# A change to a kernel

A Trainium2 kernel in Tile. Each change is traced through the code before it is run; then its result is given, and at the end why.

## The inputs

From the reference program:

~~~python
D_MODEL = 1024
BATCH = 1
SEQ = 512
DEPTH = 2
N_MIXERS = 2
SSM_GROUP = 16
SSM_GROUPS = D_MODEL // SSM_GROUP
SSM_STATE = 64
CONV_WIDTH = 3
FFN_HIDDEN = ((8 * D_MODEL + 3 * 256 - 1) // (3 * 256)) * 256
N_SSM_LAYERS = (DEPTH + 1) // 2
N_CONV_LAYERS = DEPTH // 2
RMS_EPS = 1e-6
DT_MIN = 1e-3
DT_MAX = 1e-1
kernel_name = "hybrid_s5_shortconv_adaln"
_drawn_inputs = setup_inputs
def setup_inputs(seed: int = 0) -> dict:
    key = jax.random.key(seed)
    ks = jax.random.split(key, 24)
    D, G, P, H, F = D_MODEL, SSM_GROUPS, SSM_STATE, SSM_GROUP, FFN_HIDDEN
    nrm = jax.random.normal
    x = nrm(ks[0], (BATCH, SEQ, D), jnp.float32)
    c = nrm(ks[1], (BATCH, D), jnp.float32)
    norm1_g = 1.0 + 0.02 * nrm(ks[2], (DEPTH, D), jnp.float32)
    norm2_g = 1.0 + 0.02 * nrm(ks[3], (DEPTH, D), jnp.float32)
    w_ada = 0.5 * D ** -0.5 * nrm(ks[4], (DEPTH, D, 6 * D), jnp.float32)
    b_ada = 0.01 * nrm(ks[5], (DEPTH, 6 * D), jnp.float32)
    n_idx = jnp.arange(P, dtype=jnp.float32)
    ssm_a_re = -0.5 + 0.01 * nrm(ks[6], (N_SSM_LAYERS, G, P), jnp.float32)
    ssm_a_im = math.pi * n_idx + 0.01 * nrm(ks[7], (N_SSM_LAYERS, G, P), jnp.float32)
    ssm_log_step = jax.random.uniform(ks[8], (N_SSM_LAYERS, G), jnp.float32,
                                      math.log(DT_MIN), math.log(DT_MAX))
    ssm_b_re = (2 * H) ** -0.5 * nrm(ks[9], (N_SSM_LAYERS, G, P, H), jnp.float32)
    ssm_b_im = (2 * H) ** -0.5 * nrm(ks[10], (N_SSM_LAYERS, G, P, H), jnp.float32)
    ssm_c_re = (2 * P) ** -0.5 * nrm(ks[11], (N_SSM_LAYERS, G, H, P), jnp.float32)
    ssm_c_im = (2 * P) ** -0.5 * nrm(ks[12], (N_SSM_LAYERS, G, H, P), jnp.float32)
    ssm_d = nrm(ks[13], (N_SSM_LAYERS, D), jnp.float32)
    ssm_w_out = D ** -0.5 * nrm(ks[14], (N_SSM_LAYERS, D, 2 * D), jnp.float32)
    conv_w_in = D ** -0.5 * nrm(ks[15], (N_CONV_LAYERS, D, 3 * D), jnp.float32)
    conv_w = CONV_WIDTH ** -0.5 * nrm(ks[16], (N_CONV_LAYERS, CONV_WIDTH, D), jnp.float32)
    conv_w_out = D ** -0.5 * nrm(ks[17], (N_CONV_LAYERS, D, D), jnp.float32)
    w_ffn_in = D ** -0.5 * nrm(ks[18], (DEPTH, D, 2 * F), jnp.float32)
    w_ffn_out = F ** -0.5 * nrm(ks[19], (DEPTH, F, D), jnp.float32)
    final_g = 1.0 + 0.02 * nrm(ks[20], (D,), jnp.float32)
    return {"x": x, "c": c, "norm1_g": norm1_g, "norm2_g": norm2_g,
            "w_ada": w_ada, "b_ada": b_ada,
            "ssm_a_re": ssm_a_re, "ssm_a_im": ssm_a_im, "ssm_log_step": ssm_log_step,
            "ssm_b_re": ssm_b_re, "ssm_b_im": ssm_b_im,
            "ssm_c_re": ssm_c_re, "ssm_c_im": ssm_c_im,
            "ssm_d": ssm_d, "ssm_w_out": ssm_w_out,
            "conv_w_in": conv_w_in, "conv_w": conv_w, "conv_w_out": conv_w_out,
            "w_ffn_in": w_ffn_in, "w_ffn_out": w_ffn_out, "final_g": final_g}
def setup_inputs(seed=0):
    import zlib
    import numpy as np
    out = dict(_drawn_inputs(seed))
    spreads = {}
    factors = {'norm1_g': 4.748,
     'norm2_g': 6.627,
     'b_ada': 3.072,
     'ssm_a_re': 64.0,
     'ssm_a_im': 51.432,
     'ssm_log_step': 58.864,
     'ssm_b_re': 64.0,
     'ssm_b_im': 64.0,
     'ssm_c_re': 64.0,
     'ssm_c_im': 64.0,
     'final_g': 8.783}
    for name, (base, spread) in spreads.items():
        noise = np.random.default_rng([zlib.crc32(name.encode()), seed]).standard_normal(out[name].shape)
        drawn = base * np.exp(spread * noise) if base else spread * noise
        out[name] = __import__('jax').numpy.asarray(drawn.astype(out[name].dtype))
    for name, factor in factors.items():
        out[name] = (out[name] * factor).astype(out[name].dtype)
    return out
~~~

## The kernel

This version passes the check below.

~~~python
import math
from contextlib import ExitStack
import concourse.bass as bass
import concourse.tile as tile
from concourse import mybir
from concourse._compat import with_exitstack
F32 = mybir.dt.float32
F32R = mybir.dt.float32r
I32 = mybir.dt.int32
AF = mybir.ActivationFunctionType
ALU = mybir.AluOpType
AX = mybir.AxisListType
PSUM = bass.MemoryType.PSUM
P = 128
D = 1024
T = 512
TH = T // 2
KD = D // P
F = 2816
FP = F // 256
CH = 8
NC = T // CH
EPS = 1e-6
MAGIC = 12582912.0
LOG2E = 1.4426950408889634
LN2_HI = 0.693359375
LN2_LO = -2.12194440054690583e-4
INV2PI = 0.15915494309189535
TWO_PI = (6.28125, 1.934051513671875e-3, 1.2556659146019570e-6)
PAIRS = D // 256
KB = [(0, 8), (8, 16), (16, 22)]
def f32(ap):
    return ap.bitcast(F32)
class Env:
    pass
def common(tc, ctx):
    nc = tc.nc
    e = Env()
    e.tc, e.nc = tc, nc
    e.V, e.A, e.G, e.PE, e.SP = nc.vector, nc.scalar, nc.gpsimd, nc.tensor, nc.sync
    e.cst = ctx.enter_context(tc.tile_pool(name="cst", bufs=1))
    e.wp = ctx.enter_context(tc.tile_pool(name="wp", bufs=5))
    e.bp = ctx.enter_context(tc.tile_pool(name="bp", bufs=6))
    e.pp = ctx.enter_context(tc.tile_pool(name="pp", bufs=8, space=PSUM))
    def ps(name):
        return e.pp.tile([P, 512], F32, tag="p", name=name)
    def big(name, dt=F32, pool=None):
        return (pool or e.bp).tile([P, 4096], dt, tag="big", name=name)
    def slot(shape, name, dt=F32):
        e.nslot += 1
        return e.wp.tile(shape, dt, tag=("hi", "lo")[e.nslot % 2], name=name)
    e.nslot = 0
    def tt(out, a, b, op, eng=None):
        (eng or e.V).tensor_tensor(out=out, in0=a, in1=b, op=op)
    e.ps, e.big, e.slot, e.tt = ps, big, slot, tt
    e.mul = lambda o, a, b, eng=None: tt(o, a, b, ALU.mult, eng)
    e.add = lambda o, a, b, eng=None: tt(o, a, b, ALU.add, eng)
    e.sub = lambda o, a, b, eng=None: tt(o, a, b, ALU.subtract, eng)
    e.stt = lambda o, a, s, b, op0, op1: e.V.scalar_tensor_tensor(out=o, in0=a, scalar=s, in1=b, op0=op0, op1=op1)
    e.ts = lambda o, a, s1, s2, op0, op1: e.V.tensor_scalar(out=o, in0=a, scalar1=s1, scalar2=s2, op0=op0, op1=op1)
    e.mm = lambda o, l, r, start, stop: e.PE.matmul(out=o, lhsT=l, rhs=r, start=start, stop=stop)
    e.tr = lambda o, i, idn: e.PE.transpose(out=o, in_=i, identity=idn)
    e.cp = lambda o, i: e.A.activation(out=o, in_=i, func=AF.Copy)
    e.vcp = lambda o, i: e.V.tensor_copy(out=o, in_=i)
    e.ident = e.cst.tile([P, P], F32, name="ident")
    e.ones1 = e.cst.tile([P, 2], F32, name="ones1")
    e.xT = e.cst.tile([P, KD, T], F32, name="xT")
    e.cvec = e.cst.tile([P, KD], F32, name="cvec")
    e.vec1 = e.cst.tile([P, 128], F32, name="vec1")
    e.vec2 = e.cst.tile([P, 40], F32, name="vec2")
    e.nst = e.cst.tile([P, 3, 8], F32, name="nst")
    return e
class Weights:
    RAW, BUF, EXTRA = 3, 5, 2
    def __init__(self, e):
        self.wx = None
        self.e, self.src, self.raw, self.t, self.nd, self.np, self.pos = e, [], {}, {}, 0, 0, 0
    def add(self, w, n0, k0, k1):
        self.src.append(w[k0 * P:k1 * P, n0:n0 + 256])
    def dma(self, i):
        while self.nd <= min(i, len(self.src) - 1):
            ap = self.src[self.nd]
            t = self.e.wp.tile([P, ap.shape[0] // P, 256], F32, tag="raw", bufs=self.RAW, name=f"wr{self.nd}")
            self.e.SP.dma_start(out=t, in_=ap.rearrange("(k p) n -> p k n", p=P))
            self.raw[self.nd] = t
            self.nd += 1
    def prep(self, i):
        e = self.e
        while self.np <= min(i, len(self.src) - 1):
            self.dma(self.np)
            r = self.raw.pop(self.np)
            pool = self.wx if self.wx and self.np % (self.BUF + self.EXTRA) < self.EXTRA else e.wp
            hi = pool.tile(list(r.shape), F32R, tag="hi", name=f"wh{self.np}")
            lo = pool.tile(list(r.shape), F32R, tag="lo", name=f"wl{self.np}")
            e.cp(hi, r)
            e.sub(lo, r, f32(hi))
            self.t[self.np] = (hi, lo)
            self.np += 1
            self.dma(self.np + self.RAW - 1)
    def get(self, n):
        self.prep(self.pos + self.BUF + (self.EXTRA if self.wx else 0) - 1)
        r = [self.t.pop(self.pos + i) for i in range(n)]
        self.pos += n
        return r
class Ada:
    def __init__(self, e, order):
        self.e = e
        self.todo = [(i, m, k) for i, m in order for k in range(KD)]
        self.buf, self.fin = None, []
    def step(self, n=1):
        e = self.e
        for _ in range(n):
            if self.fin:
                self.finish()
            if not self.todo:
                return
            i, m, k = self.todo.pop(0)
            if k == 0:
                self.buf = e.big(f"ada{i}{m}").rearrange("p (s n) -> p s n", s=4)
            acc, r = self.buf[:, 0], self.buf[:, 1 + k % 3]
            e.SP.dma_start(out=r, in_=e.w_ada[i, k * P:(k + 1) * P, m * D:(m + 1) * D])
            if k == 0:
                e.V.tensor_scalar_mul(out=acc, in0=r, scalar1=e.cvec[:, 0:1])
            else:
                e.stt(acc, r, e.cvec[:, k:k + 1], acc, ALU.mult, ALU.add)
            if k == KD - 1:
                self.fin.append((i, m, acc))
    def finish(self):
        e = self.e
        while self.fin:
            i, m, acc = self.fin.pop(0)
            ps = e.ps(f"adaps{i}{m}")
            for o in range(KD):
                e.mm(ps[:, o:o + 1], acc[:, o * P:(o + 1) * P], e.ones1[:, 0:1], True, True)
            v, b0 = e.mods[(i, m)], e.VB[(i, m)]
            e.add(v, ps[:, 0:KD], e.vec1[:, b0:b0 + KD])
            if m in (1, 4):
                g0 = e.VN1 if m == 1 else e.VN2[i]
                e.stt(v, v, 1.0, e.vec1[:, g0:g0 + KD], ALU.add, ALU.mult)
def rsqrt_small(e, n, src, scale):
    v, y, t = e.nst[:, 0, 0:n], e.nst[:, 1, 0:n], e.nst[:, 2, 0:n]
    e.ts(v, src, scale, EPS, ALU.mult, ALU.add)
    e.ts(y.bitcast(I32), v.bitcast(I32), -0.5, float(0x5F3759DF), ALU.mult, ALU.add)
    for _ in range(3):
        e.mul(t, y, y)
        e.stt(t, t, -0.5, v, ALU.mult, ALU.mult)
        e.stt(y, t, 1.5, y, ALU.add, ALU.mult)
    return y
@with_exitstack
def hybrid_trunk(ctx: ExitStack, tc, x, c, norm1_g, norm2_g, w_ada, b_ada,
                 ssm_a_re, ssm_a_im, ssm_log_step, ssm_b_re, ssm_b_im, ssm_c_re, ssm_c_im,
                 ssm_d, ssm_w_out, conv_w_in, conv_w, conv_w_out,
                 w_ffn_in, w_ffn_out, final_g, out):
    e = common(tc, ctx)
    nc = tc.nc
    V, A, PE, SP = e.V, e.A, e.PE, e.SP
    e.w_ada = w_ada
    e.args = dict(x=x, c=c, norm1_g=norm1_g, norm2_g=norm2_g, w_ada=w_ada, b_ada=b_ada, a_re=ssm_a_re[0],
                  a_im=ssm_a_im[0], ls=ssm_log_step[0], b=(ssm_b_re[0], ssm_b_im[0]), c_=(ssm_c_re[0], ssm_c_im[0]),
                  d=ssm_d[0], conv_w=conv_w, final_g=final_g)
    e.VB = {(0, 2): 0, (0, 3): 8, (0, 4): 16, (0, 5): 24}
    for m in range(6):
        e.VB[(1, m)] = 32 + 8 * m
    e.VN1, e.VN2, VCW = 80, (88, 96), 104
    e.mods = {k: e.cst.tile([P, KD], F32, name=f"mod{k[0]}{k[1]}") for k in e.VB}
    mods, xT = e.mods, e.xT
    ws = e.ws = Weights(e)
    ada = e.ada = Ada(e, [(0, 4), (0, 3), (0, 5), (1, 1), (1, 0), (1, 2), (1, 4), (1, 3), (1, 5)])
    NH = 2
    wo = ssm_w_out[0]
    for kh in range(2):
        for h in range(2):
            ws.add(wo, h * D, kh * 4, kh * 4 + 4)
    for o in range(1, PAIRS):
        for kh in range(2):
            for h in range(2):
                ws.add(wo, h * D + o * 256, kh * 4, kh * 4 + 4)
    def plan_ffn(i):
        for f in range(FP):
            for kh in range(2):
                for h in range(2):
                    ws.add(w_ffn_in[i], h * F + f * 256, kh * 4, kh * 4 + 4)
            for b, (k0, k1) in enumerate(KB):
                if out_at(b) == f:
                    for o in range(PAIRS):
                        ws.add(w_ffn_out[i], o * 256, k0, k0 + 4)
                        ws.add(w_ffn_out[i], o * 256, k0 + 4, k1)
    def out_at(b):
        return min(KB[b][1] // 2, FP - 1)
    plan_ffn(0)
    for o in range(PAIRS):
        for kh in range(2):
            for s in (1, 2):
                ws.add(conv_w_in[0], s * D + o * 256, kh * 4, kh * 4 + 4)
        for kh in range(2):
            ws.add(conv_w_in[0], o * 256, kh * 4, kh * 4 + 4)
    for o in range(PAIRS):
        for kh in range(2):
            ws.add(conv_w_out[0], o * 256, kh * 4, kh * 4 + 4)
    plan_ffn(1)
    SL = (slice(0, T), slice(0, TH), slice(TH, T))
    def width(s):
        return T if s == 0 else TH
    def acc3(ps, w, kk, n0, r, start, stop):
        wh, wl = w[0][:, kk, n0:n0 + P], w[1][:, kk, n0:n0 + P]
        e.mm(ps, wh, r[0], start, False)
        e.mm(ps, wl, r[0], False, False)
        e.mm(ps, wh, r[1], False, stop)
    def group(units, nk, rhs, s, tiles=None, kouter=False, hook=None, first=True, last=True):
        if tiles is None:
            tiles = [e.ps(f"o{j}") for j in range(2 * len(units))]
        outs = [t[:, 0:width(s)] for t in tiles]
        ks = [(u, kk) for u in range(len(units[0])) for kk in range(units[0][u][0].shape[1])]
        run = lambda j, i: acc3(outs[j], units[j // 2][ks[i][0]], ks[i][1], (j % 2) * P, rhs(i, s),
                                first and i == 0, last and i == len(ks) - 1)
        if kouter:
            for i in range(len(ks)):
                for j in range(len(tiles)):
                    run(j, i)
                if hook:
                    hook(i)
        else:
            for j in range(len(tiles)):
                for i in range(len(ks)):
                    run(j, i)
                if hook:
                    hook(j)
        return tiles
    def getu(npairs, nk, interleaved):
        t = ws.get(npairs * nk)
        if interleaved:
            return [[t[k * npairs + q] for k in range(nk)] for q in range(npairs)]
        return [[t[q * nk + k] for k in range(nk)] for q in range(npairs)]
    with tc.manual_schedule():
        ssm = Ssm(e)
        yT = ssm.run(group, getu)
        fp = ctx.enter_context(tc.tile_pool(name="fp", bufs=2))
        ws.wx = ctx.enter_context(tc.tile_pool(name="wx", bufs=Weights.EXTRA))
        def ft(tag, n=T, dt=F32):
            return fp.tile([P, n], dt, tag=tag, name=tag)
        accs = fp.tile([P, T], F32, tag="acc", bufs=1, name="acc")
        def square(k, s):
            if k == 0:
                A.activation(out=accs[:, SL[s]], in_=xT[:, 0, SL[s]], func=AF.Square)
            else:
                q = ft("sq")[:, 0:width(s)]
                A.activation(out=q, in_=xT[:, k, SL[s]], func=AF.Square)
                e.add(accs[:, SL[s]], accs[:, SL[s]], q)
        def resid(ps, g, k, s):
            e.stt(xT[:, k, SL[s]], ps[:, 0:width(s)], g[:, k:k + 1], xT[:, k, SL[s]], ALU.mult, ALU.add)
        class Norm:
            def __init__(self, s, gs, sh, hi, lo):
                self.s, self.gs, self.sh, self.hi, self.lo = s, gs, sh, hi, lo
            def sums(self):
                self.ps = e.ps("ssq")
                o = (self.s - 1) * TH
                for b in range(2):
                    e.mm(self.ps[:, b:b + 1], accs[:, o + b * P:o + b * P + P], e.ones1[:, 0:1], True, True)
                self.y = rsqrt_small(e, 2, self.ps[:, 0:2], 1.0 / D)
            def spread(self):
                self.r = e.ps("rstd")
                for b in range(2):
                    e.mm(self.r[:, b * P:b * P + P], self.y[:, b:b + 1].to_broadcast([P, P]), e.ident, True, True)
            def apply(self, ks):
                sl = SL[self.s]
                for k in ks:
                    t = ft("nt")[:, 0:TH]
                    e.stt(t, xT[:, k, sl], self.gs[:, k:k + 1], self.r[:, 0:TH], ALU.mult, ALU.mult)
                    A.activation(out=self.hi[:, k, sl], in_=t, func=AF.Identity, bias=self.sh[:, k:k + 1])
                    e.stt(self.lo[:, k, sl], t, self.sh[:, k:k + 1], f32(self.hi[:, k, sl]), ALU.add, ALU.subtract)
        def transition(tail, fix, gs, sh, first):
            hi = e.big("hhi", F32R).rearrange("p (k t) -> p k t", k=KD)
            lo = e.big("hlo", F32R).rearrange("p (k t) -> p k t", k=KD)
            rhs = lambda k, s: (hi[:, k, SL[s]], lo[:, k, SL[s]])
            n1, n2 = Norm(1, gs, sh, hi, lo), Norm(2, gs, sh, hi, lo)
            tiles = tail(1, None)
            for j in range(4):
                fix(j, tiles, 1)
            t2 = [e.ps(f"t2{j}") for j in range(4)]
            def hook(j):
                if j == 0:
                    n1.sums()
                fix(j, t2, 2) if j < 2 else None
                if j == 2:
                    n1.spread()
                    n1.apply([0, 1])
                    fix(2, t2, 2)
                if j == 3:
                    fix(3, t2, 2)
                    n1.apply(range(2, 8))
            tail(2, hook, t2)
            def hook2(i):
                if i == 2:
                    n2.sums()
                if i == 5:
                    n2.spread()
                    n2.apply(range(8))
            first(1, rhs, hook2)
            first(2, rhs, None)
            return hi, lo, rhs
        class Ffn:
            def __init__(self, i):
                self.i, self.hid, self.units = i, {}, None
            def evac(self, f, tiles, s):
                g0, g1, u0, u1 = tiles
                if f not in self.hid:
                    if f % 2 == 0:
                        self.cur = e.big(f"hid{f}", F32R).rearrange("p (f z q t) -> p f z q t", f=2, z=2, q=2)
                    self.hid[f] = self.cur[:, f % 2]
                th, tl = self.hid[f][:, 0], self.hid[f][:, 1]
                for q, (g, u) in enumerate(((g0, u0), (g1, u1))):
                    w = ft("sg")[:, 0:width(s)]
                    A.activation(out=w, in_=g[:, 0:width(s)], func=AF.Silu)
                    e.mul(w, w, u[:, 0:width(s)])
                    e.cp(th[:, q, SL[s]], w)
                    e.sub(tl[:, q, SL[s]], w, f32(th[:, q, SL[s]]))
            def first(self, s, rhs, hook):
                if self.units is None:
                    self.units = getu(2, 2, True)
                tiles = group(self.units, 2, rhs, s, kouter=True, hook=hook)
                self.evac(0, tiles, s)
            def rhs_of(self, b):
                k0 = KB[b][0]
                def rhs(k, s):
                    h = self.hid[(k0 + k) // 2]
                    return h[:, 0, (k0 + k) % 2, SL[s]], h[:, 1, (k0 + k) % 2, SL[s]]
                return rhs
            def fix(self, j, tiles, s, k=None):
                k = 4 + j if k is None else k
                resid(tiles[j], mods[(self.i, 5)], k, s)
                square(k, s)
            def tail(self, s, hook, tiles=None):
                if s == 1:
                    self.tu = getu(2, 2, False)
                return group(self.tu, 2, self.rhs_of(2), s, tiles=tiles, hook=hook)
            def body(self, rhs, steps):
                for f in range(1, FP):
                    tiles = group(getu(2, 2, True), 2, rhs, 0, kouter=True)
                    self.evac(f, tiles, 0)
                    ada.step(steps)
                    for b in range(len(KB)):
                        if out_at(b) == f:
                            self.out(b)
            def out(self, b):
                last = b == len(KB) - 1
                for o in range(2 if last else PAIRS):
                    tiles = group(getu(1, 2, False), 2, self.rhs_of(b), 0)
                    for j in range(2):
                        if last:
                            self.fix(j, tiles, 0, k=2 * o + j)
                        else:
                            resid(tiles[j], mods[(self.i, 5)], 2 * o + j, 0)
        yrhs = lambda k, s: (yT[k // 4][:, 0, k % 4, SL[s]], yT[k // 4][:, 1, k % 4, SL[s]])
        def glu(k, pv, pg, s):
            g = ft("sg")[:, 0:width(s)]
            A.activation(out=g, in_=pg[:, 0:width(s)], func=AF.Sigmoid)
            e.mul(g, g, pv[:, 0:width(s)])
            e.stt(xT[:, k, SL[s]], g, mods[(0, 2)][:, k:k + 1], xT[:, k, SL[s]], ALU.mult, ALU.add)
            square(k, s)
        for o in range(PAIRS - 1):
            if o == 0:
                tiles = ssm.first_tiles(group, getu, yrhs)
            else:
                tiles = group(getu(2, 2, True), 2, yrhs, 0)
            for q in range(2):
                glu(2 * o + q, tiles[q], tiles[2 + q], 0)
            ada.step(6)
        ada.finish()
        st = {}
        def glu_tail(s, hook, tiles=None):
            if s == 1:
                st["u"] = getu(2, 2, True)
            return group(st["u"], 2, yrhs, s, tiles=tiles, hook=hook)
        def glu_fix(j, tiles, s):
            if j >= 2:
                glu(6 + j - 2, tiles[j - 2], tiles[j], s)
        f0 = Ffn(0)
        hi, lo, rhs = transition(glu_tail, glu_fix, mods[(0, 4)], mods[(0, 3)], f0.first)
        f0.body(rhs, 4)
        ada.finish()
        W = lambda t, k: e.vec1[:, VCW + 8 * t + k:VCW + 8 * t + k + 1]
        zs = [None, None]
        def zrhs(k, s):
            z = zs[k // 4]
            return z[:, 0, k % 4, SL[s]], z[:, 1, k % 4, SL[s]]
        cvt = {}
        def conv_cv(k, pc, pv, s):
            if s < 2:
                cvt[k] = fp.tile([P, 10, NC], F32, tag="cv", bufs=2, name="cv")
                V.memset(cvt[k][:, 0:2, 0:1], 0.0)
            cv = cvt[k]
            j0, j1 = ((2, 10), (2, 6), (6, 10))[s]
            g = ft("sg")[:, 0:width(s)]
            e.cp(g, pc[:, 0:width(s)])
            e.mul(cv[:, j0:j1, :], g.rearrange("p (j c) -> p j c", c=NC),
                  pv[:, 0:width(s)].rearrange("p (j c) -> p j c", c=NC))
        def conv_rest(k, pb):
            cv = cvt.pop(k)
            V.tensor_copy(out=cv[:, 0:2, 1:NC], in_=cv[:, 8:10, 0:NC - 1])
            z = ft("nt")
            z3 = z.rearrange("p (j c) -> p j c", c=NC)
            A.activation(out=z3, in_=cv[:, 2:10, :], func=AF.Copy, scale=W(2, k))
            e.stt(z3, cv[:, 1:9, :], W(1, k), z3, ALU.mult, ALU.add)
            e.stt(z3, cv[:, 0:8, :], W(0, k), z3, ALU.mult, ALU.add)
            e.mul(z, z, pb)
            zt = zs[k // 4]
            e.cp(zt[:, 0, k % 4, :], z)
            e.sub(zt[:, 1, k % 4, :], z, f32(zt[:, 0, k % 4, :]))
        def conv_first(s, rhs, hook):
            if s == 1:
                zs[0] = e.big("z0", F32R).rearrange("p (z k t) -> p z k t", z=2, k=4)
                st["u"] = getu(2, 2, True)
            tiles = group(st["u"], 2, rhs, s, kouter=True, hook=hook)
            for q in range(2):
                conv_cv(q, tiles[q], tiles[2 + q], s)
        hi, lo, rhs = transition(f0.tail, f0.fix, mods[(1, 1)], mods[(1, 0)], conv_first)
        for o in range(PAIRS):
            if o:
                if o == 2:
                    zs[1] = e.big("z1", F32R).rearrange("p (z k t) -> p z k t", z=2, k=4)
                tiles = group(getu(2, 2, True), 2, rhs, 0, kouter=True)
                for q in range(2):
                    conv_cv(2 * o + q, tiles[q], tiles[2 + q], 0)
            tb = group(getu(1, 2, False), 2, rhs, 0)
            for q in range(2):
                conv_rest(2 * o + q, tb[q])
            ada.step(4)
        def conv_fix(j, tiles, s, k=None):
            k = 4 + j if k is None else k
            resid(tiles[j], mods[(1, 2)], k, s)
            square(k, s)
        for o in range(2):
            tiles = group(getu(1, 2, False), 2, zrhs, 0)
            for j in range(2):
                conv_fix(j, tiles, 0, 2 * o + j)
            ada.step(4)
        ada.step(99)
        ada.finish()
        def conv_tail(s, hook, tiles=None):
            if s == 1:
                st["u"] = getu(2, 2, False)
            return group(st["u"], 2, zrhs, s, tiles=tiles, hook=hook)
        f1 = Ffn(1)
        hi, lo, rhs = transition(conv_tail, conv_fix, mods[(1, 4)], mods[(1, 3)], f1.first)
        f1.body(rhs, 0)
        ov = out[0].rearrange("(c j) d -> j c d", j=CH)
        xg = {s: e.big(f"xg{s}").rearrange("p (k t) -> p k t", k=KD) for s in (1, 2)}
        def fin_fix(j, tiles, s):
            f1.fix(j, tiles, s)
            fin_scale(4 + j, s)
        def fin_scale(k, s):
            A.activation(out=xg[s][:, k, 0:TH], in_=xT[:, k, SL[s]], func=AF.Copy, scale=e.vec2[:, 8 + k:9 + k])
        def fin_out(n, s):
            for b in range(2):
                yo = e.slot([P, D], "yo")
                for h in range(2):
                    ps = e.ps("yt")
                    for q in range(4):
                        e.tr(ps[:, q * P:(q + 1) * P], xg[s][:, 4 * h + q, b * P:(b + 1) * P], e.ident)
                    if h == 0:
                        A.activation(out=yo[:, 0:512], in_=ps, func=AF.Copy, scale=n.y[:, b:b + 1])
                    else:
                        V.tensor_scalar_mul(out=yo[:, 512:1024], in0=ps, scalar1=n.y[:, b:b + 1])
                j0 = (s - 1) * 4 + 2 * b
                for jj in range(2):
                    (SP if jj == 0 else A).dma_start(out=ov[j0 + jj], in_=yo[jj * NC:(jj + 1) * NC, :])
        n1, n2 = Norm(1, None, None, None, None), Norm(2, None, None, None, None)
        for k in range(4):
            for s in (1, 2):
                fin_scale(k, s)
        tiles = f1.tail(1, None)
        for j in range(4):
            fin_fix(j, tiles, 1)
        t2 = [e.ps(f"t2{j}") for j in range(4)]
        def hook(j):
            if j == 0:
                n1.sums()
            fin_fix(j, t2, 2)
            if j == 2:
                fin_out(n1, 1)
        f1.tail(2, hook, t2)
        n2.sums()
        fin_out(n2, 2)
class Ssm:
    def __init__(self, e):
        self.e = e
    def run(self, group, getu):
        e = self.e
        with e.tc.tile_pool(name="sp", bufs=1) as sp:
            self.sp = sp
            self.loads()
            self.consts()
            self.params()
            self.matrices_in()
            self.rows()
            self.build_v(0)
            self.gemv(0)
            self.build_w1(0)
            self.umod(0)
            self.build_s(0)
            self.build_v(1)
            self.gemv(1)
            self.build_krev(0)
            e.ws.dma(2)
            self.build_w1(1)
            self.umod(1)
            self.build_s(1)
            self.build_krev(1)
            self.gemv_gate()
            self.y_intra(0)
            self.scan(0)
            e.ws.prep(1)
            self.y_inter(0)
            self.y_intra(1)
            self.scan(1)
            e.ws.prep(3)
            self.y_inter(1)
        return self.yT
    def first_tiles(self, group, getu, yrhs):
        return group(getu(2, 2, True), 2, yrhs, 0)
    def loads(self):
        e, sp, a = self.e, self.sp, self.e.args
        V, A, G, SP = e.V, e.A, e.G, e.SP
        self.nat = sp.tile([32, 3, 2, 64], F32, name="nat")
        self.ls = sp.tile([32, 2], F32, name="ls")
        for hf in range(2):
            rows, gr = slice(hf * 16, hf * 16 + 16), slice(hf * 32, hf * 32 + 32)
            for q, n in enumerate(("a_re", "a_im")):
                A.dma_start(out=self.nat[rows, q], in_=a[n][gr].rearrange("(t g) p -> g t p", t=2))
            A.dma_start(out=self.ls[rows, :], in_=a["ls"][gr].rearrange("(t g) -> g t", t=2))
        self.vr1 = sp.tile([P, P], F32, name="vr1")
        self.vr2 = sp.tile([40, P], F32, name="vr2")
        r128 = lambda ap: ap.rearrange("(k p) -> k p", p=P)
        SP.dma_start(out=self.vr2[0:8, :], in_=r128(a["c"][0]))
        bnat = e.big("bnat").rearrange("p (r t q h) -> p r t q h", r=2, t=2, h=16)
        self.bnat = bnat
        for r in range(2):
            for hf in range(2):
                SP.dma_start(out=bnat[hf * 16:hf * 16 + 16, r],
                             in_=a["b"][r][hf * 32:hf * 32 + 32].rearrange("(t g) p h -> g t p h", t=2))
        xtok = e.big("xtok", pool=sp).rearrange("p (f j d) -> p f j d", f=2, j=CH)
        self.xtok = xtok
        xs = a["x"][0].rearrange("(c j) d -> c j d", j=CH)
        for hf in range(2):
            for t in range(2):
                b = hf * 2 + t
                SP.dma_start(out=xtok[t * 64:t * 64 + 64, hf], in_=xs[:, :, b * 256:b * 256 + 256])
        self.cnat = e.slot([P, 1024], "cnat").rearrange("p (r f b q) -> p r f b q", r=2, f=2, b=2)
        for r in range(2):
            for f in range(2):
                for t in range(2):
                    g0 = f * 32 + t * 16
                    A.dma_start(out=self.cnat[:, r, f, :, t * 64:t * 64 + 64],
                                in_=a["c_"][r][g0:g0 + 16].rearrange("(b e) h p -> (e h) b p", e=8))
        self.dn = sp.tile([64, P], F32, name="dn")
        V.memset(self.dn, 0.0)
        A.dma_start(out=self.dn[:, 112:128], in_=a["d"].rearrange("(g h) -> g h", h=16))
        G.memset(e.ident, 0.0)
        G.affine_select(out=e.ident, in_=e.ident, compare_op=ALU.not_equal, fill=1.0, base=0, pattern=[[-1, P]],
                        channel_multiplier=1)
        V.memset(e.ones1, 1.0)
        G.dma_start(out=self.vr2[8:16, :], in_=r128(a["final_g"]))
        G.dma_start(out=self.vr2[16:32, :], in_=r128(a["b_ada"][0, 0:2 * D]))
        G.dma_start(out=self.vr2[32:40, :], in_=r128(a["norm1_g"][0]))
        G.dma_start(out=self.vr1[0:32, :], in_=r128(a["b_ada"][0, 2 * D:]))
        G.dma_start(out=self.vr1[32:80, :], in_=r128(a["b_ada"][1]))
        G.dma_start(out=self.vr1[80:88, :], in_=r128(a["norm1_g"][1]))
        G.dma_start(out=self.vr1[88:104, :], in_=a["norm2_g"].rearrange("i (k p) -> (i k) p", p=P))
        G.dma_start(out=self.vr1[104:128, :], in_=a["conv_w"][0].rearrange("w (k p) -> (w k) p", p=P))
        self.araw = {}
    def aload(self, col, kh):
        e = self.e
        t = e.slot([P, 4, 256], f"aw{col}{kh}")
        e.SP.dma_start(out=t, in_=e.w_ada[0, kh * 512:kh * 512 + 512, col:col + 256].rearrange("(k p) n -> p k n", p=P))
        return t
    def consts(self):
        e, sp, V = self.e, self.sp, self.e.V
        idn = e.ident
        self.mask8 = sp.tile([P, 8], F32, name="mask8")
        self.s16 = sp.tile([P, 16], F32, name="s16")
        self.s64 = sp.tile([P, 64], F32, name="s64")
        self.selh = sp.tile([P, 8, 16], F32, name="selh")
        self.selc = sp.tile([P, 2, 64], F32, name="selc")
        red = lambda o, i: V.tensor_reduce(out=o, in_=i, axis=AX.X, op=ALU.add)
        red(self.mask8, idn.rearrange("p (g h) -> p g h", h=16))
        red(self.s16, idn.rearrange("p (g h) -> p h g", h=16))
        red(self.s64, idn.rearrange("p (t c) -> p c t", t=2))
        e.vcp(self.selh, self.s16.unsqueeze(1).to_broadcast([P, 8, 16]))
        e.vcp(self.selc, self.s64.unsqueeze(1).to_broadcast([P, 2, 64]))
        ps = e.ps("cps")
        e.tr(ps[:, 0:40], self.vr2, idn[0:40, 0:40])
        e.A.activation(out=e.cvec, in_=ps[:, 0:8], func=AF.Silu)
        e.vcp(e.vec2[:, 8:40], ps[:, 8:40])
    def params(self):
        e, sp, V = self.e, self.sp, self.e.V
        mul, add, sub, stt, ts = e.mul, e.add, e.sub, e.stt, e.ts
        nat = self.nat
        e.vcp(nat[:, 2], self.ls.unsqueeze(2).to_broadcast([32, 2, 64]))
        ps = e.ps("aps")
        for q in range(3):
            e.tr(ps[:, q * 32:q * 32 + 32], nat[:, q].rearrange("g t p -> g (t p)"), e.ident[0:32, 0:32])
        scr = sp.tile([P, 21, 32], F32, name="scr")
        (LR, LI, DT, X1, X2, X3, N1, TH_, RR, ZZ, SN, CS, MG, AR, AI, DEN, QR, QI, T1, T2, T3) = (
            scr[:, i, :] for i in range(21))
        it = sp.tile([P, 32], I32, name="it")
        V.tensor_scalar_min(out=LR, in0=ps[:, 0:32], scalar1=-1e-4)
        e.vcp(LI, ps[:, 32:64])
        def expf(out, src):
            ts(X1, src, -88.0, 88.0, ALU.max, ALU.min)
            ts(X3, X1, LOG2E, MAGIC, ALU.mult, ALU.add)
            V.tensor_scalar_sub(out=X3, in0=X3, scalar1=MAGIC)
            stt(X2, X3, -LN2_HI, X1, ALU.mult, ALU.add)
            stt(X2, X3, -LN2_LO, X2, ALU.mult, ALU.add)
            ts(it, X3, 127.0, 8388608.0, ALU.add, ALU.mult)
            co = [1.0 / math.factorial(k) for k in range(8)]
            V.tensor_scalar_mul(out=X1, in0=X2, scalar1=co[7])
            for k in range(6, 0, -1):
                stt(X1, X1, co[k], X2, ALU.add, ALU.mult)
            stt(out, X1, 1.0, it.bitcast(F32), ALU.add, ALU.mult)
        expf(DT, ps[:, 64:96])
        mul(MG, LR, DT)
        mul(TH_, LI, DT)
        ts(N1, TH_, INV2PI, MAGIC, ALU.mult, ALU.add)
        V.tensor_scalar_sub(out=N1, in0=N1, scalar1=MAGIC)
        stt(RR, N1, -TWO_PI[0], TH_, ALU.mult, ALU.add)
        stt(RR, N1, -TWO_PI[1], RR, ALU.mult, ALU.add)
        stt(RR, N1, -TWO_PI[2], RR, ALU.mult, ALU.add)
        V.tensor_scalar_mul(out=RR, in0=RR, scalar1=0.5)
        mul(ZZ, RR, RR)
        sc_ = [(-1.0) ** k / math.factorial(2 * k + 1) for k in range(7)]
        cc_ = [(-1.0) ** k / math.factorial(2 * k) for k in range(8)]
        V.tensor_scalar_mul(out=SN, in0=ZZ, scalar1=sc_[6])
        V.tensor_scalar_mul(out=CS, in0=ZZ, scalar1=cc_[7])
        for k in range(6, 0, -1):
            if k < 6:
                stt(SN, SN, sc_[k], ZZ, ALU.add, ALU.mult)
            stt(CS, CS, cc_[k], ZZ, ALU.add, ALU.mult)
        stt(SN, SN, 1.0, RR, ALU.add, ALU.mult)
        expf(MG, MG)
        stt(AI, CS, 1.0, SN, ALU.add, ALU.mult)
        stt(AI, AI, 2.0, MG, ALU.mult, ALU.mult)
        mul(T1, SN, SN)
        ts(T1, T1, -2.0, 1.0, ALU.mult, ALU.add)
        mul(AR, T1, MG)
        mul(DEN, LR, LR)
        mul(T2, LI, LI)
        add(DEN, DEN, T2)
        V.reciprocal(out=DEN, in_=DEN)
        V.tensor_scalar_sub(out=T1, in0=AR, scalar1=1.0)
        mul(T2, T1, LR)
        mul(T3, AI, LI)
        add(T2, T2, T3)
        mul(QR, T2, DEN)
        mul(T2, AI, LR)
        mul(T3, T1, LI)
        sub(T2, T2, T3)
        mul(QI, T2, DEN)
        self.q = (QR, QI)
        pw = sp.tile([P, 2, 9, 32], F32, name="pw")
        ptmp = sp.tile([P, 2, 4, 32], F32, name="ptmp")
        self.pd = sp.tile([P, 2, 32, 7], F32, name="pd")
        self.pa = sp.tile([P, 2, 32, 8], F32, name="pa")
        e.vcp(pw[:, 0, 1, :], AR)
        e.vcp(pw[:, 1, 1, :], AI)
        def cm(n, k):
            d, s = slice(1 + k, 1 + k + n), slice(1, 1 + n)
            br = pw[:, 0, k:k + 1, :].to_broadcast([P, n, 32])
            bi = pw[:, 1, k:k + 1, :].to_broadcast([P, n, 32])
            t0, t1 = ptmp[:, 0, 0:n, :], ptmp[:, 1, 0:n, :]
            mul(t0, pw[:, 1, s, :], bi)
            mul(t1, pw[:, 1, s, :], br)
            mul(pw[:, 0, d, :], pw[:, 0, s, :], br)
            mul(pw[:, 1, d, :], pw[:, 0, s, :], bi)
            sub(pw[:, 0, d, :], pw[:, 0, d, :], t0)
            add(pw[:, 1, d, :], pw[:, 1, d, :], t1)
        cm(1, 1)
        cm(2, 2)
        cm(4, 4)
        for r in range(2):
            e.vcp(self.pa[:, r].rearrange("p g k -> p k g"), pw[:, r, 1:9, :])
            for k in range(7):
                e.cp(self.pd[:, r, :, k], pw[:, r, 7 - k, :])
        self.co = sp.tile([P, 4, 2, 2, 2, 16], F32, name="co")
        pr, pi = pw[:, 0, 8, :], pw[:, 1, 8, :]
        for lv in range(4):
            h = lambda z: z.rearrange("p (f g) -> p f g", f=2)
            cl = self.co[:, lv].rearrange("p f r s g -> p r s f g")
            e.vcp(cl[:, 0, 0], h(pr))
            V.tensor_scalar_mul(out=cl[:, 0, 1], in0=h(pi), scalar1=-1.0)
            e.vcp(cl[:, 1, 0], h(pi))
            e.vcp(cl[:, 1, 1], h(pr))
            if lv < 3:
                nr, ni = scr[:, 2 * lv, :], scr[:, 2 * lv + 1, :]
                mul(T1, pr, pr)
                mul(T2, pi, pi)
                stt(ni, pr, 2.0, pi, ALU.mult, ALU.mult)
                sub(nr, T1, T2)
                pr, pi = nr, ni
    def matrices_in(self):
        e, sp = self.e, self.sp
        mul, add, sub = e.mul, e.add, e.sub
        idn = e.ident
        bps = [e.ps("bps0"), e.ps("bps1")]
        bn = self.bnat.rearrange("p r t q h -> p r (t q) h")
        for r in range(2):
            for h in range(16):
                e.tr(bps[r][:, h * 32:h * 32 + 32], bn[0:32, r, :, h], idn[0:32, 0:32])
        bt = [b.rearrange("p (h g) -> p g h", g=32) for b in bps]
        bbs = [e.ps("bb0"), e.ps("bb1")]
        self.bb = [b.rearrange("p (g h) -> p g h", h=16) for b in bbs]
        tmp = sp.tile([P, 2, 32, 16], F32, name="bbt")
        qr, qi = (q.unsqueeze(2).to_broadcast([P, 32, 16]) for q in self.q)
        mul(tmp[:, 0], qi, bt[1])
        mul(tmp[:, 1], qi, bt[0])
        mul(self.bb[0], qr, bt[0])
        mul(self.bb[1], qr, bt[1])
        sub(self.bb[0], self.bb[0], tmp[:, 0])
        add(self.bb[1], self.bb[1], tmp[:, 1])
        ct = e.slot([P, 1024], "ct").rearrange("p (r g h) -> p r g h", r=2, h=16)
        self.ct = ct
        for r in range(2):
            ps = e.ps(f"ctp{r}")
            for f in range(2):
                for b in range(2):
                    o = (f * 2 + b) * P
                    e.tr(ps[:, o:o + P], self.cnat[:, r, f, b, :], idn)
            e.A.activation(out=ct[:, r].rearrange("p g h -> p (g h)"), in_=ps, func=AF.Copy,
                           scale=1.0 if r == 0 else -1.0)
        self.w3 = [None, None]
        for hf in range(2):
            self.build_w3(hf)
        ps = e.ps("dps")
        e.tr(ps[:, 0:64], self.dn, idn[0:64, 0:64])
        self.dcol = sp.tile([P, 64], F32, name="dcol")
        e.cp(self.dcol, ps[:, 0:64])
    def build_w3(self, hf):
        e = self.e
        t = e.big(f"w3{hf}").rearrange("p (r g j h) -> p r g j h", r=2, g=16, j=8)
        self.w3[hf] = t
        sh = [P, 8, 8, 16]
        for r in range(2):
            for g0 in range(0, 16, 8):
                gs = slice(hf * 16 + g0, hf * 16 + g0 + 8)
                pr, pi = (self.pa[:, z, gs, :].unsqueeze(3).to_broadcast(sh) for z in range(2))
                m0, m1 = (self.ct[:, z, gs, :].unsqueeze(2).to_broadcast(sh) for z in (r, 1 - r))
                q = self.sp.tile(sh, F32, tag="w3t", bufs=1, name="w3t")
                d = t[:, r, g0:g0 + 8]
                e.mul(q, pi, m1, e.G)
                e.mul(d, pr, m0, e.G)
                (e.add if r == 0 else e.sub)(d, d, q, e.G)
    def rows(self):
        e, sp, A = self.e, self.sp, self.e.A
        xt = self.xtok
        ssq = sp.tile([P, 2, CH], F32, name="ssq")
        s8 = sp.tile([P, CH], F32, name="s8")
        junk = e.slot([P, 256], "junk")
        for hf in range(2):
            for j in range(CH):
                A.activation(out=junk, in_=xt[:, hf, j, :], func=AF.Square, accum_out=ssq[:, hf, j:j + 1])
        e.add(s8, ssq[:, 0], ssq[:, 1])
        ps = e.ps("sps")
        e.mm(ps[:, 0:CH], self.selc.rearrange("p t c -> p (t c)"), s8, True, True)
        rst = rsqrt_small(e, CH, ps[:, 0:CH], 1.0 / D)
        hrow = e.big("hrow").rearrange("p (f g j h) -> p f g j h", f=2, g=16, j=CH)
        u = e.big("u").rearrange("p (f g c) -> p f g c", f=2, c=NC)
        self.u = u
        for hf in range(2):
            for j in range(CH):
                A.activation(out=hrow[:, hf, :, j, :], in_=xt[:, hf, j, :].rearrange("p (g h) -> p g h", h=16),
                             func=AF.Copy, scale=rst[:, j:j + 1])
            for b in range(2):
                pt = [e.ps("up0"), e.ps("up1")]
                for g in range(8):
                    for t in range(2):
                        q = slice(t * 64, t * 64 + 64)
                        e.tr(pt[t][:, g * 64:g * 64 + 64],
                             hrow[q, hf, b * 8 + g].rearrange("p j h -> p (j h)"), e.ident[q, q])
                for t in range(2):
                    g0 = t * 16 + b * 8
                    e.cp(u[:, hf, g0:g0 + 8].rearrange("p g c -> p (g c)"), pt[t])
        for hf in range(2):
            for q in range(2):
                for jq in range(2):
                    ps = e.ps("xtp")
                    for j in range(4):
                        e.tr(ps[:, j * P:j * P + P], xt[:, hf, jq * 4 + j, q * P:q * P + P], e.ident)
                    dst = e.xT[:, hf * 4 + q:hf * 4 + q + 3:2, jq * 256:jq * 256 + 256]
                    e.cp(dst.rearrange("p t (j c) -> p t j c", c=NC), ps.rearrange("p (j t c) -> p t j c", j=4, t=2))
        ps = e.ps("vps")
        e.tr(ps[:, 0:P], self.vr1, e.ident)
        e.vcp(e.vec1, ps[:, 0:P])
        self.v, self.w1, self.w2, self.yp, self.yT = {}, {}, {}, {}, {}
        self.gu = sp.tile([P, 2, 2, 32], F32, name="gu")
        self.sx = e.big("sx").rearrange("p (f c r g) -> p f c r g", f=2, c=NC, r=2)
        e.V.memset(self.sx[:, :, 0], 0.0)
    def build_v(self, hf):
        e = self.e
        t = e.big(f"v{hf}").rearrange("p (r g j h) -> p r g j h", r=2, g=16, j=8)
        self.v[hf] = t
        sh = [P, 4, 7, 16]
        for g0 in range(0, 16, 4):
            gs = slice(hf * 16 + g0, hf * 16 + g0 + 4)
            pr, pi = (self.pd[:, z, gs, :].unsqueeze(3).to_broadcast(sh) for z in range(2))
            for r in range(2):
                m0, m1 = (self.bb[z][:, gs, :].unsqueeze(2).to_broadcast(sh) for z in (r, 1 - r))
                q = e.ps("vq")[:, 0:448].rearrange("p (g j h) -> p g j h", g=4, j=7)
                d = t[:, r, g0:g0 + 4, 0:7, :]
                e.mul(q, pi, m1)
                e.mul(d, pr, m0)
                (e.sub if r == 0 else e.add)(d, d, q)
        for r in range(2):
            e.cp(t[:, r, :, 7, :], self.bb[r][:, hf * 16:hf * 16 + 16, :])
    def build_w1(self, hf):
        e = self.e
        t = e.big(f"w1{hf}", pool=self.sp if hf else None).rearrange("p (g r q) -> p g r q", g=16, r=2)
        self.w1[hf] = t
        for g in range(0, 16, 2):
            ps = e.ps("w1p")
            for b in range(2):
                for r in range(2):
                    o = (2 * b + r) * P
                    e.tr(ps[:, o:o + P], self.v[hf][:, r, g + b].rearrange("p j h -> p (j h)"), e.ident)
            e.cp(t[:, g:g + 2].rearrange("p g r q -> p (g r q)"), ps)
    def gemv(self, hf):
        e = self.e
        ps = e.ps(f"gmv{hf}")
        for m in (1, 0):
            for cb in range(2):
                w = [self.aload(m * D + hf * 512 + cb * 256, kh) for kh in range(2)]
                for q in range(2):
                    o = m * 4 + cb * 2 + q
                    for k in range(KD):
                        e.mm(ps[:, o:o + 1], w[k // 4][:, k % 4, q * P:q * P + P], e.cvec[:, k:k + 1], k == 0, k == KD - 1)
        gm = self.sp.tile([P, 2, 4], F32, tag="gm", bufs=2, name="gm")
        e.add(gm[:, 0], ps[:, 4:8], e.vec2[:, 24 + hf * 4:28 + hf * 4])
        e.add(gm[:, 1], ps[:, 0:4], e.vec2[:, 16 + hf * 4:20 + hf * 4])
        e.stt(gm[:, 0], gm[:, 0], 1.0, e.vec2[:, 32 + hf * 4:36 + hf * 4], ALU.add, ALU.mult)
        gx = self.sp.tile([P, 8, 8], F32, tag="gx", bufs=2, name="gx")
        e.mul(gx, gm.rearrange("p v k -> p (v k)").unsqueeze(2).to_broadcast([P, 8, 8]),
              self.mask8.unsqueeze(1).to_broadcast([P, 8, 8]))
        ps = e.ps("gup")
        e.mm(ps[:, 0:64], self.selh.rearrange("p j h -> p (j h)"), gx.rearrange("p a b -> p (a b)"), True, True)
        e.vcp(self.gu[:, hf].rearrange("p v g -> p (v g)"), ps[:, 0:64])
    def gemv_gate(self):
        e = self.e
        ps = e.ps("gmvg")
        for cb in range(4):
            w = [self.aload(2 * D + cb * 256, kh) for kh in range(2)]
            for q in range(2):
                o = cb * 2 + q
                for k in range(KD):
                    e.mm(ps[:, o:o + 1], w[k // 4][:, k % 4, q * P:q * P + P], e.cvec[:, k:k + 1], k == 0, k == KD - 1)
        e.add(e.mods[(0, 2)], ps[:, 0:KD], e.vec1[:, 0:KD])
    def umod(self, hf):
        e, u, gu = self.e, self.u, self.gu
        for g in range(32):
            s, b = gu[:, hf, 0, g:g + 1], gu[:, hf, 1, g:g + 1]
            if g % 2 == 0:
                e.A.activation(out=u[:, hf, g, :], in_=u[:, hf, g, :], func=AF.Identity, scale=s, bias=b)
            else:
                e.ts(u[:, hf, g, :], u[:, hf, g, :], s, b, ALU.mult, ALU.add)
    def build_s(self, hf):
        e, t = self.e, self.sx[:, hf]
        for b in range(4):
            ps = e.ps("sps")
            for i in range(4):
                gp = b * 4 + i
                for r in range(2):
                    for tq in range(2):
                        o = (r * 4 + i) * 64
                        e.mm(ps[tq * 64:tq * 64 + 64, o:o + 64], self.w1[hf][:, gp, r, tq * 64:tq * 64 + 64],
                             self.u[:, hf, tq * 16 + gp, :], True, True)
            src = ps.rearrange("p (r i c) -> p c r i", r=2, i=4)
            e.cp(t[:, 1:, :, b * 4:b * 4 + 4], src[:, 0:NC - 1])
    def build_krev(self, hf):
        e = self.e
        kr = e.slot([P, 32, 16], "krev")
        pst = [e.ps("krp0"), e.ps("krp1")]
        for gp in range(16):
            for r in range(2):
                for t in range(2):
                    q = slice(t * 64, t * 64 + 64)
                    e.mm(pst[t][:, gp * 16:gp * 16 + 16], self.v[hf][q, r, gp].rearrange("p j h -> p (j h)"),
                         self.ct[q, r, hf * 16 + gp], r == 0, r == 1)
        e.mul(kr, self.dcol[:, hf * 32:hf * 32 + 32].unsqueeze(2).to_broadcast([P, 32, 16]),
              e.ident[:, 112:128].unsqueeze(1).to_broadcast([P, 32, 16]))
        for t in range(2):
            e.add(kr[:, t * 16:t * 16 + 16], kr[:, t * 16:t * 16 + 16],
                  pst[t][:, 0:256].rearrange("p (g h) -> p g h", h=16))
        w = e.big(f"w2{hf}").rearrange("p (j g h) -> p j g h", j=CH, h=16)
        self.w2[hf] = w
        e.G.memset(w, 0.0)
        for j in range(CH):
            n = 16 * (j + 1)
            e.A.dma_start(out=w[0:n, j], in_=kr[P - n:P])
    def y_intra(self, hf):
        e = self.e
        self.yp[hf] = []
        for b in range(4):
            ps = e.ps("yps")
            self.yp[hf].append(ps)
            for i in range(4):
                for t in range(2):
                    g = t * 16 + b * 4 + i
                    e.mm(ps[t * 64:t * 64 + 64, i * P:i * P + P], self.u[:, hf, g, :], self.w2[hf][:, :, g, :],
                         i == 0, False)
    def scan(self, hf):
        e = self.e
        X = self.sx[:, hf]
        cp = e.ps("scc")
        cf = cp[:, 0:256].rearrange("p (l r s g) -> p l r (s g)", l=4, r=2, s=2)
        e.vcp(cf, self.co[:, :, hf].rearrange("p l r s g -> p l r (s g)"))
        def step(src, dst, n, lv):
            for a in range(0, n, 8):
                b = min(n, a + 8)
                m = b - a
                q = e.ps("scq")[:, 0:64 * m].rearrange("p (n r x) -> p n r x", n=m, r=2)
                e.mul(q, src[:, a:b].rearrange("p n r g -> p n (r g)").unsqueeze(2).to_broadcast([P, m, 2, 32]),
                      cf[:, lv].unsqueeze(1).to_broadcast([P, m, 2, 32]))
                q2 = q.rearrange("p n r (s g) -> p n r s g", s=2)
                for s in range(2):
                    e.add(dst[:, a:b], dst[:, a:b], q2[:, :, :, s, :])
        for lv in range(3):
            s = 1 << lv
            n = (NC - 1) // (2 * s)
            step(X[:, s:2 * s * n:2 * s], X[:, 2 * s:2 * s * n + 1:2 * s], n, lv)
        for i in range(8, NC - 8, 8):
            step(X[:, i:i + 1], X[:, i + 8:i + 9], 1, 3)
        for lv in (2, 1, 0):
            s = 1 << lv
            n = NC // (2 * s) - 1
            step(X[:, 2 * s:2 * s * n + 1:2 * s], X[:, 3 * s:2 * s * n + s + 1:2 * s], n, lv)
    def y_inter(self, hf):
        e = self.e
        y2 = e.big(f"yT{hf}", F32R).rearrange("p (z k t) -> p z k t", z=2, k=4)
        self.yT[hf] = y2
        yts = []
        for b in range(4):
            ps = self.yp[hf][b]
            for i in range(4):
                gp = b * 4 + i
                for r in range(2):
                    for t in range(2):
                        q = slice(t * 64, t * 64 + 64)
                        e.mm(ps[q, i * P:i * P + P], self.sx[q, hf, :, r, gp],
                             self.w3[hf][q, r, gp].rearrange("p j h -> p (j h)"), False, i == 3 and r == 1)
            if b % 2 == 0:
                yts.append(e.slot([P, CH, 8, 16], "yt"))
            e.A.activation(out=yts[-1][:, :, b % 2 * 4:b % 2 * 4 + 4, :].rearrange("p j g h -> p g j h"),
                           in_=ps.rearrange("p (g j h) -> p g j h", g=4, j=CH), func=AF.Gelu_apprx_tanh)
        for b in range(2):
            for jq in range(2):
                ps = e.ps("ytp")
                for j in range(4):
                    e.tr(ps[:, j * P:j * P + P], yts[b][:, jq * 4 + j].rearrange("p g h -> p (g h)"), e.ident)
                pv = ps.rearrange("p (j t c) -> p t j c", j=4, t=2)
                dst = [y2[:, z, b:b + 3:2, jq * 256:jq * 256 + 256].rearrange("p t (j c) -> p t j c", c=NC)
                       for z in range(2)]
                e.cp(dst[0], pv)
                e.sub(dst[1], pv, f32(dst[0]))
_INS = ["x", "c", "norm1_g", "norm2_g", "w_ada", "b_ada", "ssm_a_re", "ssm_a_im", "ssm_log_step",
        "ssm_b_re", "ssm_b_im", "ssm_c_re", "ssm_c_im", "ssm_d", "ssm_w_out", "conv_w_in", "conv_w",
        "conv_w_out", "w_ffn_in", "w_ffn_out", "final_g"]
_OUTS = [((1, 512, 1024), "float32")]
def kernel(**inputs):
    import numpy as _np
    import concourse.bacc as _bacc
    import concourse.tile as _tile
    from concourse import mybir as _mybir
    from concourse.bass_utils import run_bass_kernel_spmd as _run
    nc = _bacc.Bacc("TRN2", target_bir_lowering=False, num_devices=1)
    arrays, args = {}, []
    for name in _INS:
        a = _np.ascontiguousarray(inputs[name])
        arrays[f"in_{name}_dram"] = a
        args.append(nc.dram_tensor(f"in_{name}_dram", a.shape, _mybir.dt.from_np(a.dtype), kind="ExternalInput").ap())
    for i, (shape, dtype) in enumerate(_OUTS):
        dt = _mybir.dt.from_np(_np.dtype(dtype))
        args.append(nc.dram_tensor(f"out_{i}_dram", shape, dt, kind="ExternalOutput").ap())
    with _tile.TileContext(nc) as tc:
        hybrid_trunk(tc, *args)
    r = _run(nc, [arrays], core_ids=[0])
    got = tuple(r.results[0][f"out_{i}_dram"] for i in range(len(_OUTS)))
    return got[0]
~~~

## The check

Each version is built for the chip and then run in the instruction-level simulator with its race detector on. The run must end, and the outputs must be finite and agree with the reference within bounds. A version can fail by a data race, a semaphore race, a deadlock, NaN or inf, wrong values, a read of memory that it has not written, or a refusal by the build. The simulator fills memory that was never written with NaN and refuses most reads of bytes that still belong to an earlier tile. Tile gives a tile its slot at its first write; tiles of one tag take their slots in the order in which the code first writes them, while other ready work may be reordered; a deadlock over slots is found when the kernel is built.

## Change 1, to the kernel above

~~~diff
--- before.py
+++ after.py
@@ -109,9 +109,8 @@
         self.buf, self.fin = None, []
     def step(self, n=1):
         e = self.e
+        self.finish()
         for _ in range(n):
-            if self.fin:
-                self.finish()
             if not self.todo:
                 return
             i, m, k = self.todo.pop(0)
@@ -125,6 +124,7 @@
                 e.stt(acc, r, e.cvec[:, k:k + 1], acc, ALU.mult, ALU.add)
             if k == KD - 1:
                 self.fin.append((i, m, acc))
+                return
     def finish(self):
         e = self.e
         while self.fin:
@@ -364,7 +364,7 @@
                 tiles = group(getu(2, 2, True), 2, yrhs, 0)
             for q in range(2):
                 glu(2 * o + q, tiles[q], tiles[2 + q], 0)
-            ada.step(6)
+            ada.step(8)
         ada.finish()
         st = {}
         def glu_tail(s, hook, tiles=None):
@@ -434,7 +434,8 @@
             for j in range(2):
                 conv_fix(j, tiles, 0, 2 * o + j)
             ada.step(4)
-        ada.step(99)
+        while ada.todo:
+            ada.step(8)
         ada.finish()
         def conv_tail(s, hook, tiles=None):
             if s == 1:
~~~

### Trace

1. The diff in order.
- `Ada.step`: `self.finish()` moves ahead of the loop. It touches a PSUM tile of tag "p", `mods` and reads of `acc`.
- `Ada.step`: a `return` follows `self.fin.append`, so a call ends at k == 7.
- GLU loop: `ada.step(6)` becomes `ada.step(8)`, which moves the "big" tiles of pool bp (6 slots).
- After the conv output loop: `ada.step(99)` becomes `while ada.todo: ada.step(8)`.

2. Counting the work: the order list has 9 pairs of 8 k-steps, 72 in all. Can the early return leave a vector unfinished?
- GLU o=0 runs (0,4) k0..7 and leaves it in `fin`.
- o=1 finishes (0,4) and runs (0,3).
- o=2 finishes (0,3) and runs (0,5).
- The `ada.finish()` after the loop finishes (0,5).

`transition` then reads `mods[(0, 4)]` and `mods[(0, 3)]`, both written. `f0.out` reads `mods[(0, 5)]` first at f=4, later still.

3. f0.body makes ten calls of `step(4)`.
- f=1: (1,1) k0..3. f=2: k4..7, return.
- f=3: finish (1,1), then (1,0) k0..3. f=4: k4..7.
- f=5,6 take (1,2). f=7,8 take (1,4). f=9,10 take (1,3).

The early return never cuts a call short, because the boundaries fall on multiples of 4. The total is 24+40=64. `ada.finish()` after the body writes (1,3). The second transition reads (1,1) and (1,0), written at f=3 and f=5. `conv_fix` reads (1,2), written at f=7.

4. Conv loop: o=0 runs (1,5) k0..3, o=1 runs k4..7, and o=2 finishes it at the head of `step(4)`. At o=3 `todo` is empty, so it returns. The two later `step(4)` calls do nothing. `while ada.todo` is entered with an empty list, so it cannot spin; in any case each call pops at least one item. `mods[(1, 5)]` is written before f1 uses it. `f1.body(rhs, 0)` now calls `finish()` with an empty `fin`, so nothing is emitted.

5. Do "big" slots run out? Live tiles at each first write:
- GLU: yT0, yT1 and one ada tile, 3. Each finish comes before the next ada tile is written.
- Transition 1: yT0, yT1, hhi, hlo, 4. The ada (0,5) tile is already finished, so the count is one lower than before.
- f=1: hhi, hlo, hid0, ada, 4. f=2: hid2, 5.
- f=3: (1,1) is finished before (1,0) is written, 5.
- f=4: hid4, 6, exactly the pool. `out(0)` then takes the last reads of hid0 and hid2 (k 0..7).
- f=5: hhi, hlo, hid4, ada, 4. f=6: hid6, 5. f=7: 5.
- f=8: hid8, 6. `out(1)` then ends hid4 and hid6.
- f=9: 4. f=10: hid10, 5.
- Transition 2: hid8, hid10 and the new hhi, hlo, 4. The old pair was last read by the f=10 group.
- Conv o=2: hhi, hlo, z0, z1 and ada (1,5), 5. z1 is written in `conv_rest` before the finish.

No first write needs a seventh slot.

6. Could SP and the Vector engine block each other with eight k-steps in one call? The raw part is `self.buf[:, 1 + k % 3]`. The DMA for k=3 overwrites the part that k=0 used, so it waits for that multiply, which itself needs the k=0 DMA, `e.cvec` (written long before) and earlier Vector work. k=7 waits for k=4 in the same way. Weight DMAs queued behind on SP are needed only by later instructions. Every wait points back in program order, so no cycle forms.

7. PSUM: `finish` takes one "p" tile. At each call the group tiles have had their reads written: `glu` for all four, `evac` for all four, `conv_rest` for tb. So no held accumulation competes with it for the 8 banks. The column matmuls each use start and stop True and nothing accumulates across them. The Trainium skill's PSUM page says first_mm clears bits and not data, so earlier columns stay.

8. Early finish inputs: (0,4) now finishes in the second `step`, reading `e.vec1` columns 16..23 and 88..95. `rows()` wrote `vec1` long before. The k order of the sum is unchanged, so each vector has the same arithmetic.

9. Weighing: no fault was found. The riskiest new access is the (1,0) ada tile at f=3 followed by hid4 at f=4, with 6 of 6 slots held. The finish of (1,1) at the head of `step` closes it. The forecast is that the check is met.

Verdict before the run: it passes the check (chance of passing: 95 in 100).

### Result

The version passed the check.

## Why change 1 passed

A near version deadlocked:

~~~text
DeadlockException: Deadlock detected!
Tile ada10_3485 (needed by I-3486, InstDMACopy from kernel.py::120) is waiting for a slot of tag 'big' of pool 'bp' (bufs=6); all of that tag's slots are held by ada11_3189, hhi_2311, hid0_2787, hid2_3174, hid4_3470, hlo_2312.
If the tiles on a line above must be live at the same time, raise bufs= for their tag or give some of them another tag.
  line 979, in kernel: with _tile.TileContext(nc) as tc:
~~~

From that version to this one:

~~~diff
--- before.py
+++ after.py
@@ -125,4 +125,5 @@
             if k == KD - 1:
                 self.fin.append((i, m, acc))
+                return
     def finish(self):
         e = self.e
@@ -364,5 +365,5 @@
             for q in range(2):
                 glu(2 * o + q, tiles[q], tiles[2 + q], 0)
-            ada.step(6)
+            ada.step(8)
         ada.finish()
         st = {}
@@ -434,5 +435,6 @@
                 conv_fix(j, tiles, 0, 2 * o + j)
             ada.step(4)
-        ada.step(99)
+        while ada.todo:
+            ada.step(8)
         ada.finish()
         def conv_tail(s, hook, tiles=None):
~~~

The tight place is pool bp's tag "big" (6 slots) in `f0.body`.

In the near version, too, `step` runs `finish()` only at its head. Three `ada.step(6)` calls consume 18 k-steps, ending at (0,5) k1, so vector boundaries fall inside later `step(4)` calls. At f=4 the call runs (1,1) k6..7, then goes on to (1,0) k0. The (1,1) `acc` is still unread by `finish`. Its slot and those of hhi, hlo, hid0, hid2 and hid4 are exactly the six holders in the message. The `finish` that frees ada11, and `self.out(b)`, which frees hid0 and hid2, both come later in the code.

Here `ada.step(8)` consumes 24 k-steps, three whole vectors. Each vector then takes two `step(4)` calls. (1,1) ends with f=2, the head of `step` at f=3 finishes it, and (1,0) takes a slot after that. hid4 at f=4 makes six.

With these counts the new `return` fires only on a call's last item, so `ada.step(8)` alone sets the alignment. The original kernel was protected by `if self.fin:` inside the loop. The slot rule comes from the message: a tile waits while all slots of its tag are held.

On a chip. No chip run of this version is shown, and a pass in the simulator leaves that open.

The trace in hindsight. The forecast was right. Steps 3 and 5 decided it: calls aligned to whole vectors, and at most six "big" tiles live, at f=4 and f=8. Step 9's credit is incomplete: the near version has the head-of-`step` finish too, and still deadlocked. What it lacked was the alignment shown in steps 2 and 3. The pass settles the slot count, the SP and Vector question of step 6 as far as build and simulator go, and the vector values.

To carry over. When a deferred release runs only at the start of a batched call, count items per call against the item group. A batch that crosses a group boundary holds the old and the new tile together, so recount the pool's slots at its fullest point.
